# A change to a kernel

A Trainium2 kernel in Tile. Each change is traced through the code before it is run; then its result is given, and at the end why.

## The inputs

From the reference program:

~~~python
D_MODEL = 1024
BATCH = 1
SEQ = 256
DEPTH = 1
PLE_DIM = 256
D_FF = 2816
FFN_RES_WEIGHT = 0.5
NORM_EPS = 1e-6
Q_BLOCK = 128
MLA_HEADS = 8
MLA_NOPE = 64
MLA_ROPE = 32
MLA_QK = MLA_NOPE + MLA_ROPE
MLA_V = 64
Q_LORA = 384
KV_LORA = 256
ROPE_BASE = 10000.0
SB_HEADS = 8
SB_HEAD_DIM = 64
SB_WIDTH = SB_HEADS * SB_HEAD_DIM
MLA_WIDTH = MLA_HEADS * MLA_V
COL_CQ = Q_LORA
COL_CKV = KV_LORA
COL_KROPE = MLA_ROPE
COL_SB = 3 * SB_WIDTH
COL_GATES = 2 * D_MODEL
IN_COLS = COL_CQ + COL_CKV + COL_KROPE + COL_SB + COL_GATES
SPLITS = list(np.cumsum([COL_CQ, COL_CKV, COL_KROPE, COL_SB])[:])
CHUNK = 64
EPS = 1e-6
N_HEADS = 16
N_KV_HEADS = 4
HEAD_DIM = 64
ROPE_DIM = HEAD_DIM // 4
ROPE_THETA = 500000.0
IDX_HEADS = 8
IDX_DIM = 64
TOPK_MAX = 256
SSD_D_INNER = 2 * D_MODEL
SSD_HEAD_DIM = 64
SSD_HEADS = SSD_D_INNER // SSD_HEAD_DIM
SSD_GROUPS = 4
SSD_STATE = 128
SSD_CONV = 4
SSD_XBC = SSD_D_INNER + 2 * SSD_GROUPS * SSD_STATE
N_EXPERT_GROUPS = 4
EXPERTS_PER_GROUP = 8
def setup_inputs(seed=0):
    out = dict(first_inputs(seed))
    for name, value in second_inputs(seed + 1).items():
        if name != "x":
            out[name + "_2"] = value
    return out
def setup_inputs(seed=0):
    import zlib
    import numpy as np
    out = dict(_drawn_inputs(seed))
    spreads = {}
    factors = {'ffn1_norm': 2.852,
     'mix_norm': 2.894,
     'q_latent_norm': 5.7,
     'kv_latent_norm': 4.305,
     'q_head_norm': 6.384,
     'k_head_norm': 5.091,
     'ffn2_norm': 3.634,
     'ple_norm': 45.32,
     'q_norm_2': 41.453,
     'k_norm_2': 45.699,
     'idx_k_norm_2': 15.123,
     'conv_b_2': 3.037,
     'ssd_norm_2': 26.608,
     'b_route_group_2': 31.72,
     'b_route_expert_2': 32.536,
     'd_skip_2': 2.889,
     'ffn_norm_2': 8.0}
    for name, (base, spread) in spreads.items():
        noise = np.random.default_rng([zlib.crc32(name.encode()), seed]).standard_normal(out[name].shape)
        drawn = base * np.exp(spread * noise) if base else spread * noise
        out[name] = __import__('jax').numpy.asarray(drawn.astype(out[name].dtype))
    for name, factor in factors.items():
        out[name] = (out[name] * factor).astype(out[name].dtype)
    return out
~~~

## The kernel

This version passes the check below. Parts that the changes do not touch are left out, as marked.

~~~python
import itertools
import math
from contextlib import ExitStack, nullcontext
import numpy as np
import concourse.bass as bass
import concourse.tile as tile
from concourse import mybir
from concourse.masks import make_identity
from concourse._compat import with_exitstack
F32 = mybir.dt.float32
FR = mybir.dt.float32r
BF = mybir.dt.bfloat16
# ... lines 13 to 17 left out
T = 256
D = 1024
DFF = 2816
# ... lines 21 to 25 left out
DEFQ = 3
DEF1 = 2
DEFX = 3
ORD = "z0 q0 x4 z1 x5 z2 x0 z3"
BT = 1
HP = 0
PAUSE = 2
CAP, FAR = 32, 1024
# ... lines 34 to 41 stand in the diff
        return self.l[k // self.per][:, k % self.per, t * 128:(t + 1) * 128]
@with_exitstack
def tile_blocks(ctx, tc, a, out):
    nc = tc.nc
    V, S, G, PE = nc.vector, nc.scalar, nc.gpsimd, nc.tensor
    keep = tc.keep_in_program_order
    cp = ctx.enter_context(tc.tile_pool(name="consts", bufs=1))
    wp = ctx.enter_context(tc.tile_pool(name="weights", bufs=4))
    hp = ctx.enter_context(tc.tile_pool(name="heap", bufs=1))
    sp = ctx.enter_context(tc.tile_pool(name="small", bufs=8))
    pp = ctx.enter_context(tc.tile_pool(name="psum", bufs=1, space=PSUM))
    ctx.enter_context(tc.manual_schedule(engines={mybir.EngineType.Pool}))
    NB = {"b4": 25, "b2": 7, "b1": 8}
    count = [0]
# ... lines 56 to 60 left out
    def heap(shape, dt=F32, name="x"):
        n = int(np.prod(shape[1:])) * (2 if dt == BF else 4)
        tag = "b1" if n <= 1024 else "b2" if n <= 2048 else "b4"
        assert n <= 4096
        return hp.tile(shape, dt, tag=tag, name=uid(name), bufs=NB[tag])
    def small(shape, dt=F32, name="s"):
        n = int(np.prod(shape[1:])) * 4
        assert n <= 256
        tag, bufs = ("sm", 48) if n <= 64 else ("md", 7)
        return sp.tile(shape, dt, tag=tag, name=uid(name), bufs=bufs)
    BANKS = {"mm": 3, "o": 1, "at": 2, "tp": 2}
    def mm(shape=(128, 512), tag="mm"):
        return pp.tile(list(shape), F32, tag=tag, name=uid(tag), bufs=BANKS[tag])
    def tp():
        return pp.tile([128, 4, 128], F32, tag="tp", name=uid("tp"), bufs=2)
    def at(shape):
        return pp.tile(list(shape), F32, tag="at", name=uid("at"), bufs=2)
    def bc(ap, shape):
        return ap.to_broadcast(shape)
# ... lines 80 to 96 left out
    def row_bcast(ap, n, name, pool=None, eng=G):
        t = (pool or cp).tile([128, n], F32, name=name) if pool is None else heap([128, n], name=name)
        eng.dma_start(t, bass.AP(tensor=ap.tensor, offset=ap.offset, ap=[[0, 128], [1, n]]))
# ... lines 100 to 104 left out
        G.tensor_tensor(out=r0, in0=ms, in1=phalf[:, :n], op=ALU.pow)
        u = small([128, n], name="u")
        V.scalar_tensor_tensor(u, r0, -0.5, r0, op0=ALU.mult, op1=ALU.mult)
        V.tensor_tensor(u, u, ms, op=ALU.mult)
        r = small([128, n], name=name)
        V.scalar_tensor_tensor(r, u, 1.5, r0, op0=ALU.add, op1=ALU.mult)
        return r
    def new_split(kc, name, width=T):
# ... lines 113 to 134 stand in the diff
            n = shape[0] // 2
            halves.pop()
            nc.sync.dma_start(raw[:, :n], src[:, :n])
            nc.sync.dma_start(raw[:, n:], src[:, n:])
        elif isinstance(src, list):
            for p, c, part in src:
                nc.sync.dma_start(raw[p, c], part)
        else:
            nc.sync.dma_start(raw, src)
        return split_w([cut(raw) for cut in cuts])
    def split_w(parts):
        res = []
        for part in parts:
            hi = wp.tile(list(part.shape), FR, tag="w4", name=uid("hi"), bufs=10)
            lo = wp.tile(list(part.shape), FR, tag="w4", name=uid("lo"), bufs=10)
            first = pins.pop() if pins else lambda x: x
            first(S.copy(hi, part))
            first(V.tensor_tensor(lo, part, hi.bitcast(F32), op=ALU.subtract))
            res.append((hi, lo))
        return res
    def load_rows(w, k0, kc, n0, nw, rows=None):
        step = 1 if nw > 512 else 2
        starts = list(range(0, kc, step))
        got = load_w((rows or w_src)(w, k0, kc, n0, nw), [kc, nw],
                     [lambda raw, c=c: raw[:, c:min(c + step, kc), :] for c in starts])
        return [(hi, lo, k0 + c, min(step, kc - c)) for (hi, lo), c in zip(got, starts)]
    def w_src(w, k0, kc, n0, nw):
        return w[k0 * 128:(k0 + kc) * 128, n0:n0 + nw].rearrange("(c p) n -> p c n", p=128)
    def mm3(ps, xh, xl, wh, wl, first, last):
        PE.matmul(ps, xh, wh, start=first, stop=False)
        PE.matmul(ps, xh, wl, start=False, stop=False)
        PE.matmul(ps, xl, wh, start=False, stop=last)
    late = []
    def defer(fn, n=DEF):
        if n:
            late.append([n, fn])
        else:
            fn()
    def tick():
        for e in late:
            e[0] -= 1
        while late and late[0][0] <= 0:
            late.pop(0)[1]()
# ... lines 178 to 180 left out
    def gemm(sx, w, KC, blocks, consume, tag="mm", rows=None):
        for bi, (n0, nw) in enumerate(blocks):
            ps = [mm((128, nw), tag if isinstance(tag, str) else tag[bi]) for _ in range(2)]
            for k0 in range(0, KC, 4):
                kc = min(4, KC - k0)
                for hi, lo, c0, m in load_rows(w, k0, kc, n0, nw, rows):
                    for t in range(2):
                        for c in range(m):
                            k = c0 + c
                            mm3(ps[t], sx.hi(k, t), sx.lo(k, t), hi[:, c, :], lo[:, c, :], k == 0, k == KC - 1)
                    if c0 + m == KC:
                        for t in range(2):
                            consume(t, bi, n0, nw, ps[t])
                    tick()
                    yield True
    def gemm_f(sx, w, KC, n0, nw, consume, tag="mm"):
        nf = nw // 128
        ps = [mm(tag=tag) for _ in range((nf + 1) // 2)]
        for k0 in range(0, KC, 4):
# ... lines 200 to 213 stand in the diff
                        consume(i, n, p.rearrange("p (i t) -> p i t", i=2)[:, :n, :])
                tick()
                yield True
    def gemm_out(sx, w, KC, consume, done, late=4, between=None):
        ps = [[mm(), mm()], [mm(), mm(tag="o")]]
        def part(t, hi, lo, k):
            for nb in range(2):
                c = slice(nb * 512, nb * 512 + 512)
                mm3(ps[t][nb], sx.hi(k, t), sx.lo(k, t), hi[:, 0, c], lo[:, 0, c], k == 0, k == KC - 1)
        pend = []
        for k0 in range(0, KC, 2):
            for hi, lo, k, _ in load_rows(w, k0, min(2, KC - k0), 0, D):
                if k < KC - late:
                    for t in range(2):
                        part(t, hi, lo, k)
                    tick()
                    yield True
                else:
                    pend.append((hi, lo, k))
        for t in range(2):
            for p in pend:
                part(t, *p)
            for nb in range(2):
                consume(t, nb, ps[t][nb])
# ... lines 238 to 241 left out
            yield True
    def run(steps):
        for _ in steps:
            pass
        flush()
    def weave(main, other, ratio):
        due = 0.0
        for _ in main:
            due += ratio
            while due >= 1.0:
                due -= 1.0
                next(other, None)
    class Prep:
        def __init__(self, gain, name, normal=False):
            self.src, self.name, self.normal, self.x = gain, name, normal, None
            self.r, self.hg = [None, None], [None, None]
        def load(self, eng=G):
            self.gain = row_bcast(self.src, D, "gain", hp, eng)
# ... lines 260 to 266 stand in the diff
            halves = [slice(0, 512), slice(512, 1024)]
            if not self.normal:
                for i, c in enumerate(halves):
                    V.tensor_tensor(hg[:, c], h[:, c], self.gain[:, c], op=ALU.mult)
                    split_T(hg[:, c], self.x, t, 4 * i, 4, later)
            for i, c in enumerate(halves):
                S.activation(junk[:, c], h[:, c], AF.Square, accum_out=ss[:, i:i + 1])
            V.tensor_tensor(ss[:, 0:1], ss[:, 0:1], ss[:, 1:2], op=ALU.add)
            r = self.r[t] = rstd(ss[:, 0:1], 1, D)
            if self.normal:
                for i, c in enumerate(halves):
                    V.scalar_tensor_tensor(hg[:, c], h[:, c], r, self.gain[:, c], op0=ALU.mult, op1=ALU.mult)
                    split_T(hg[:, c], self.x, t, 4 * i, 4)
    def residual(h, weight, done, into=None):
        hn = into or [None, None]
        def consume(t, nb, ps):
            if nb == 0 and not into:
                hn[t] = heap([128, D], name="h")
            c = slice(nb * 512, nb * 512 + 512)
            V.scalar_tensor_tensor(hn[t][:, c], ps, weight[t], h[t][:, c], op0=ALU.mult, op1=ALU.add)
        done.load()
        return hn, consume, lambda t: done.feed(t, hn[t])
    def by_token(r):
        d = heap([128, 256], name="diag")
        p = at((128, 256))
        for t in range(2):
            V.tensor_scalar(d[:, t * 128:(t + 1) * 128], ident, r[t], -1.0, op0=ALU.mult, op1=ALU.mult)
        PE.matmul(p, neg_one, d, start=True, stop=True)
        row = heap([128, 256], name="rowr")
        S.copy(row, p)
        return row
    def ffn(h, px, w_in, w_out, done, between=None):
        sx, r = px.x, px.r
        gx = new_split(22, "gx")
        row = None
        rh = [small([128, 1], name="rh") for _ in range(2)]
        for n0 in range(0, DFF, 512):
            nw = min(512, DFF - n0)
            sa = [None, None]
            def on_a(i, n, ps):
                sa[i] = heap([128, n, 256], name="sa")
                V.tensor_tensor(sa[i], ps, bc(row[:, None, :], [128, n, 256]), op=ALU.mult)
                S.activation(sa[i], sa[i], AF.Silu)
            def on_b(i, n, ps):
                k = n0 // 128 + 2 * i
                V.tensor_tensor(sa[i], ps, sa[i], op=ALU.mult)
                hi, lo = [z[k // 4][:, k % 4:k % 4 + n, :] for z in (gx.h, gx.l)]
                S.copy(hi, sa[i])
                V.tensor_tensor(lo, sa[i], hi.bitcast(F32), op=ALU.subtract)
            ga = gemm_f(sx, w_in, 8, n0, nw, on_a)
            if row is None:
                next(ga)
                next(ga)
                row = by_token(r)
                for t in range(2):
                    V.tensor_scalar(rh[t], r[t], 0.5, None, op0=ALU.mult)
            run(ga)
            run(gemm_f(sx, w_in, 8, DFF + n0, nw, on_b, "at"))
        hn, consume, fin = residual(h, rh, done)
        run(gemm_out(gx, w_out, 22, consume, fin, between=between))
        return hn
    def rope_tables():
        inv = cp.tile([128, 16], F32, name="inv")
        G.dma_start(inv, bass.AP(tensor=a["c_inv"].tensor, offset=a["c_inv"].offset, ap=[[0, 128], [1, 16]]))
        pos_i = cp.tile([128, 2], I32, name="pos_i")
        G.dma_start(pos_i, bass.AP(tensor=a["positions"].tensor, offset=a["positions"].offset, ap=[[1, 128], [128, 2]]))
        yield
        pos = cp.tile([128, 2], F32, name="pos")
        keep(V.tensor_copy(pos, pos_i))
# ... lines 336 to 343 left out
        rest = 2 * math.pi
        for _ in range(5):
            e = math.floor(math.log2(rest)) - 7
            piece = math.floor(rest / 2.0 ** e) * 2.0 ** e
            rest -= piece
# ... lines 349 to 351 left out
        V.tensor_tensor(a1, a1, n, op=ALU.add)
# ... lines 353 to 360 left out
        yield cs, sn
    def rope(x, cs, sn, nh, half, eng=None):
# ... lines 363 to 365 left out
        cb = bc(cs[:, None, :, :], [128, nh, 2, half])
# ... lines 367 to 369 left out
        for j in range(2):
            E.tensor_tensor(t2[:, :, j, :], xa[:, :, 1 - j, :], bc(sn[:, None, j, :], [128, nh, half]), op=ALU.mult)
        E.tensor_tensor(xa, t1, t2, op=ALU.add)
    def to_T(src, dst, n, width):
        for j in range(0, n, 4):
            m = min(4, n - j)
            p = tp()
            for c in range(m):
                PE.transpose(p[:width, c, :], src[:, (j + c) * width:(j + c + 1) * width], ident)
            S.copy(dst[:width, j:j + m, :], p[:width, :m, :])
    def attention(units):
# ... lines 381 to 383 left out
        def products(js):
            for j in js:
                u, gi = flat[j]
                n, nk = len(u["groups"][gi]), u["t"] + 1
                banks[j] = at((128, n, nk * 128))
# ... lines 389 to 393 left out
            for j in js:
                m0, mask = flat[j][0]["mask"]()
                PE.matmul(banks[j][:, :, m0:], ident_b, bc(mask[:, None, :], [128, n, nk * 128 - m0]), start=False, stop=True)
# ... lines 397 to 420 left out
        def turn(j):
# ... lines 422 to 424 left out
            p = tp()
# ... lines 426 to 431 left out
        def values(j):
# ... lines 433 to 435 left out
            if gi == 0:
                u["po"] = mm((128, 4, 128), "o")
            last = gi == len(u["groups"]) - 1
            for i in range(0, len(heads), 2):
                for kt in range(nk):
                    for c in range(2):
                        hd = heads[i + c]
                        col, chunk = u["place"](hd)
                        PE.matmul(u["po"][col * 64:col * 64 + 64, chunk, :], u["value"](kt, hd), pt[:, (i + c) * nk + kt, :],
                                  start=(gi == 0 and i == 0 and kt == 0), stop=(last and i == len(heads) - 2 and kt == nk - 1))
            if last:
# ... lines 447 to 453 left out
                dst, k0 = u["out"]
                hi, lo = [z[k0 // 4][:, :, u["t"] * 128:u["t"] * 128 + 128] for z in (dst.h, dst.l)]
# ... lines 456 to 471 left out
    def mixer1(h, px, consts, done, before=None, between=None):
        g_ql, g_kvl, g_qh, g_kh, cs, sn = consts
        w_in = a["w_in"]
        sx, r = px.x, px.r
# ... lines 476 to 497 left out
        row = [by_token(r)]
# ... lines 499 to 523 left out
        def on_kv(t, bi, n0, nw, ps):
            src = ps.rearrange("p (h j d) -> p h j d", h=4, j=2)
# ... lines 526 to 549 left out
        def sb(i):
# ... lines 551 to 561 left out
        def stick():
# ... lines 563 to 565 left out
            def products(hd):
                j, halves = hd // 2, (slice(0, 64), slice(64, 128))
                both = state[hd], state[hd + 1] = [at((128, 384)) for _ in range(2)]
# ... lines 569 to 593 left out
            def values(hd):
# ... lines 595 to 603 left out
                if i == 1:
                    hi, lo = [z[0][:, g * 2:g * 2 + 2, :] for z in (ox["sb"].h, ox["sb"].l)]
# ... lines 606 to 643 left out
        hn, consume, fin = residual(h, (0.5, 0.5), done)
# ... lines 645 to 648 left out
    def ple_proj():
        pw = [heap([128, D], name="pw") for _ in range(2)]
        px = new_split(2, "p")
# ... lines 652 to 676 left out
        V.tensor_reduce(out=top, in_=eq, axis=AX.X, op=ALU.max)
        oh = small([128, n], name="oh")
        V.tensor_scalar(oh, eq, top, None, op0=ALU.is_equal)
# ... lines 680 to 705 left out
        keep(V.tensor_reduce(out=mine, in_=eq.rearrange("p a h -> p h a"), axis=AX.X, op=ALU.add))
        row16, kind = small([128, 16], name="row16"), small([128, 4], name="kind")
        V.tensor_reduce(out=row16, in_=eq, axis=AX.X, op=ALU.add)
        V.tensor_reduce(out=kind, in_=row16.rearrange("p (g k) -> p k g", k=4), axis=AX.X, op=ALU.add)
# ... lines 710 to 716 left out
        V.tensor_reduce(out=sgn[:, 5:], in_=row16.rearrange("p (g k) -> p g k", k=4), axis=AX.X, op=ALU.add)
# ... lines 718 to 724 left out
        for c0, n0, n in ((0, 2048, 72), (72, 7240, 32)):
# ... lines 726 to 729 left out
        V.tensor_tensor(wl, wn, wh.bitcast(F32), op=ALU.subtract)
        yield cs2, sn2, g_q, g_k, g_ik, b_dt, a_neg, d_row, tri, upper, m_later, mine, sgn, cw, wh, wl
    def block2(x, px, consts, done):
        w_in = a["w_in_2"]
        cs2, sn2, g_q, g_k, g_ik, b_dt, a_neg, d_row, tri, upper, m_later, mine, sgn, cw, wh, wl = consts
        sx = px.x
# ... lines 736 to 759 left out
        def heads_of(ps, n, gain, dst):
            V.tensor_tensor(dst, ps.rearrange("p (h d) -> p h d", d=64), bc(gain[:, None, :], [128, n, 64]), op=ALU.mult)
# ... lines 762 to 766 left out
        def on_kv(t, bi, n0, nw, ps):
            S.copy(v2[t].rearrange("p h d -> p (h d)"), ps[:, 256:])
# ... lines 769 to 772 left out
            V.tensor_tensor(kd, bc(k[:, :, None, :], [128, 4, 2, 64]), bc(rh[:, :, None, None], [128, 4, 2, 64]), op=ALU.mult)
            defer(lambda: to_T(kd.rearrange("p h j d -> p (h j d)"), kT2[:, :, tok(t)], 4, 128), DEFK)
        sc_q = [small([128, 16], name="scq") for _ in range(2)]
        def on_q(t, bi, n0, nw, ps):
# ... lines 777 to 784 left out
        def choose():
            score = [heap([128, (t + 1) * 128], name="score") for t in range(2)]
            for t in range(2):
# ... lines 788 to 790 left out
                for gi, heads in enumerate(groups):
                    if gi % 2 == 0:
                        both = [at((128, n, nk)) for _ in range(2)]
                        for i in range(n):
                            for j in range(2):
                                hd = groups[gi + j][i]
                                pr = slice(hd % 2 * 64, hd % 2 * 64 + 64)
                                PE.matmul(both[j][:, i, :], iqT[pr, hd // 2, tok(t)], ikT[pr, 0, :nk], start=(i == 0), stop=(i == n - 1))
                    ps = both[gi % 2]
# ... lines 800 to 806 left out
                    yield True
                V.memset(score[t][:64, nk - 64:], NEG)
            for _ in range(8):
# ... lines 810 to 814 left out
                yield True
# ... lines 816 to 818 left out
        oax = new_split(8, "oatt")
        def dsa_unit(t, half):
            n = 4 if t == 0 else 2
            nk = (t + 1) * 128
            def score(hd):
                pr = slice(hd % 2 * 64, hd % 2 * 64 + 64)
                return qT2[half][pr, hd % 8 // 2, tok(t)], kT2[pr, hd // 4, :nk]
            def widen(wide, inv):
                for b in range(2):
                    G.tensor_copy(wide.rearrange("p (c b) d -> p c b d", b=2)[:, :, b, :].rearrange("p (g a) d -> p g a d", a=2),
                                  bc(inv.rearrange("p (g b a) -> p g b a", b=2, a=2)[:, :, b, :, None], [128, 2, 2, 64]))
# ... lines 830 to 836 left out
        def conv_pair(pre, f0):
            ps = heap([128, 2, 256], name="pre")
            S.copy(ps, pre)
            y = heap([128, 2, 256], name="conv")
            for i in range(2):
                f = f0 + i
                S.activation(y[:, i, :], ps[:, i, :], AF.Identity, bias=cw[:, 4, f:f + 1], scale=cw[:, 3, f:f + 1])
                for j in range(1, 4):
                    V.scalar_tensor_tensor(y[:, i, j:], ps[:, i, :T - j], cw[:, 3 - j, f:f + 1], y[:, i, j:],
# ... lines 846 to 853 left out
            def turn():
                p = tp()
                for t in range(2):
                    for i in range(2):
                        PE.transpose(p[:, 2 * t + i, :], y[:, i, tok(t)], ident)
                g, c = f0 // 4, f0 % 4 * 128
                S.copy(xs[g][:, :, c:c + 256], p.rearrange("p (t i) d -> p t (i d)", t=2))
            defer(turn, DEFX)
        def xbc(b):
            n0 = 4168 + 512 * b
            ps = [mm() for _ in range(2)]
            for k0 in (0, 4):
# ... lines 866 to 878 stand in the diff
                    tick()
                    yield True
        dtx = small([128, 2, 32], name="dtx")
        dt = small([128, 2, 32], name="dt")
        da = small([128, 2, 32], name="da")
        def narrow():
            for t in range(2):
                ps = at((128, 104))
                for k in range(8):
                    mm3(ps, sx.hi(k, t), sx.lo(k, t), wh[:, k, :], wl[:, k, :], k == 0, k == 7)
                on_ik(t, ps)
                V.tensor_tensor(dtx[:, t, :], ps[:, 72:], b_dt, op=ALU.add)
                yield True
        dec = small([128, 2, 32], name="dec")
        seg = {}
        def sums():
            odd, alt, own, other, minus = [sgn[:, i:i + 1] for i in range(5)]
            rep = heap([128, 2, 4, 4, 8], name="rep")
            for t in range(2):
                V.tensor_copy(rep[:, t], bc(da[:, t, :].rearrange("p (g h) -> p g h", g=4)[:, :, None, :], [128, 4, 4, 8]))
            ps = at((128, 256))
            for t in range(2):
                PE.matmul(ps[:, tok(t)], rep[:, t].rearrange("p g k h -> p (g k h)"), tri, start=(t == 0), stop=(t == 1))
            hi, part = heap([128, 256], FR, name="cshi"), heap([128, 256], name="cspart")
            S.copy(hi, ps)
            S.activation(part, ps, AF.Identity, scale=odd)
            x = heap([128, 256], FR, name="cs")
            V.scalar_tensor_tensor(x, hi.bitcast(F32), alt, part, op0=ALU.mult, op1=ALU.add)
            V.tensor_scalar(part, x.bitcast(F32), own, other, op0=ALU.mult, op1=ALU.add)
            V.tensor_scalar(x, x.bitcast(F32), minus, own, op0=ALU.mult, op1=ALU.add)
            left = seg["left"] = heap([128, 4, 256], FR, name="left")
            V.tensor_tensor(left, bc(x.bitcast(F32)[:, None, :], [128, 4, 256]), bc(sgn[:, 5:, None], [128, 4, 256]), op=ALU.mult)
            for t in range(2):
                right = seg[t] = heap([128, 8, 128], FR, name="right")
                V.tensor_tensor(right, bc(part[:, None, tok(t)], [128, 8, 128]), bc(mine[:, :, None], [128, 8, 128]), op=ALU.mult)
        def steps():
# ... lines 915 to 927 left out
            V.tensor_tensor(da, dt, bc(a_neg[:, None, :], [128, 2, 32]), op=ALU.mult)
            sums()
            pe_ = at((128, 2, 32))
# ... lines 931 to 934 left out
        def overlaps():
            cbm, cbo = heap([128, 4, 2, 128], name="cbm"), heap([128, 4, 128], name="cbo")
            for g in range(4):
                ps = at((128, 3, 128))
                for i, (tb, tc_) in enumerate(((0, 0), (1, 1), (0, 1))):
                    PE.matmul(ps[:, i, :], bT[:, g, tok(tb)], cT[:, g, tok(tc_)], start=(i == 0), stop=(i == 2))
                V.tensor_tensor(cbm[:, g], ps[:, :2, :], bc(tri[:, None, :], [128, 2, 128]), op=ALU.mult)
                S.copy(cbo[:, g, :], ps[:, 2, :])
            state["cb"] = cbm, cbo
        def weights(g, t):
            hs = slice(g * 8, g * 8 + 8)
            M = heap([128, 8, 128], name="M")
            for i in range(2):
                h4 = slice(4 * i, 4 * i + 4)
                ps = at((128, 4, 128))
                PE.matmul(ps, seg["left"][:, g, tok(t)], seg[t][:, h4, :], start=True, stop=False)
                PE.matmul(ps, ident_b, bc(m_later[:, None, :], [128, 4, 128]), start=False, stop=True)
                S.activation(M[:, h4, :], ps, AF.Exp)
                V.tensor_tensor(M[:, h4, :], M[:, h4, :], bc(state["cb"][0][:, g, None, t, :], [128, 4, 128]), op=ALU.mult)
# ... lines 954 to 957 left out
            V.tensor_tensor(xdt, xv, bc(dt[:, t, hs, None], [128, 8, 64]), op=ALU.mult)
            V.tensor_tensor(ys[g][:, t], xv, bc(d_row[:, hs, None], [128, 8, 64]), op=ALU.mult)
            state[g, t] = M, xdt
            if t == 0:
                xw = state[g] = heap([128, 8, 64], name="xw")
                V.tensor_tensor(xw, xdt, bc(dec[:, 0, hs, None], [128, 8, 64]), op=ALU.mult)
        def take(g, t):
            hs = slice(g * 8, g * 8 + 8)
            M, xdt = state[g, t]
            y = ys[g][:, t]
            if t == 1:
                pof = at((128, 8, 64))
                PE.matmul(pof, state["cb"][1][:, g, :], state[g], start=True, stop=True)
                yo = heap([128, 8, 64], name="yo")
                V.tensor_tensor(yo, pof, bc(dec[:, 1, hs, None], [128, 8, 64]), op=ALU.mult)
                V.tensor_tensor(y, y, yo, op=ALU.add)
            py = mm((128, 8, 64), "o")
            for i in range(8):
                for c in (slice(0, 64), slice(64, 128)):
                    PE.matmul(py[c, i, :], M[:, i, c], xdt[:, i, :], start=(i == 0), stop=(i == 7))
            V.tensor_tensor(y, py, y, op=ALU.add)
        def ssd():
            units = [(g, t) for g in range(4) for t in range(2)]
            for j in range(10):
                if j < 8:
                    g, t = units[j]
                    if g and t == 0:
                        run(xb[g])
                    weights(g, t)
                    yield True
                if 1 <= j < 9:
                    take(*units[j - 1])
                    yield True
                if j >= 2:
                    gated(*units[j - 2])
                    yield True
        def gated(g, t):
            if t == 0:
                run(z[g])
# ... lines 997 to 1055 left out
        hn, consume, fin = residual(x, (0.5, 0.5), done, x)
# ... lines 1057 to 1062 left out
        G.iota(rev, pattern=[[-1, 8]], base=8, channel_multiplier=0, allow_small_or_imprecise_dtypes=True)
        slots = cp.tile([128, 128], F32, name="slots")
        G.iota(slots, pattern=[[1, 128]], base=0, channel_multiplier=0, allow_small_or_imprecise_dtypes=True)
        marks = cp.tile([128, CAP], F32, name="marks")
        G.iota(marks, pattern=[[1, CAP]], base=-FAR, channel_multiplier=0, allow_small_or_imprecise_dtypes=True)
        before = select_mask(BF, "before", (1.0, 0.0), ALU.is_gt, 0, -1, 1)
# ... lines 1069 to 1083 left out
        for nm, c0, n in (("b_route_group_2", 0, 4), ("b_route_expert_2", 4, 32)):
# ... lines 1085 to 1097 left out
    def moe_loads():
        def places():
            n = AHEAD
            while True:
# ... lines 1102 to 1107 left out
                for _ in range(10):
                    yield wp.tile([128, 1024], F32, tag="w4", name=uid("wq"), bufs=10)
                n = AGAIN
        place = places()
        for q, what in moe_order():
            for nm in NAMES[:2] if what == "gu" else NAMES[2:]:
                for half in range(2):
                    for e in range(4 * q, 4 * q + 4):
                        w = next(place)
                        if (q, what) == (7, "d"):
                            src = a[nm][e // 8][e % 8].rearrange("(p r) f -> p r f", p=128)
                            keep(nc.sync.dma_start(w.rearrange("p (r f) -> p r f", r=2), src[:, :, half * 512:half * 512 + 512]))
                        else:
                            src = rows_of(a[nm][e // 8][e % 8], what)
                            keep(nc.sync.dma_start(w, src[half] if what == "gu" else src[:, half * 1024:half * 1024 + 1024]))
                        yield w
    class Route:
        def __init__(self, consts):
            self.consts = consts
            self.hi, self.lo, self.sel, self.mark, self.cw, self.P = [[None, None] for _ in range(6)]
        def load(self):
            wr, g_col = self.consts[6:8]
            V.tensor_tensor(wr, wr, bc(g_col[:, :, None], [128, 8, 36]), op=ALU.mult)
# ... lines 1131 to 1164 left out
        def gather(self, g, tags):
# ... lines 1166 to 1169 left out
            def part(k, t, parts=(0, 1)):
                if ps[k // 2] is None:
                    ps[k // 2] = mm((128, 2, 256))
                P[t] = self.P[t].rearrange("p e s -> p (e s)")
                pin = keep if tags[0] and k + t == 0 else lambda x: x
                for i in parts:
                    src = (self.hi, self.lo)[i]
                    pin(PE.matmul(ps[k // 2][:, k % 2, :], src[t][k], P[t],
                                  start=(k % 2 + t + i == 0), stop=(k % 2 + t + i == 3)))
# ... lines 1179 to 1201 left out
        def choose(self, t, lg, then):
# ... lines 1203 to 1217 left out
            rest = heap([128, 32], name="rest")
# ... lines 1219 to 1241 left out
    def moe(x, px, loads):
        rev, slots, marks, before, ones, pick, _, _, g_exp, _ = px.consts
# ... lines 1244 to 1265 left out
        def gate_up(q):
# ... lines 1267 to 1282 left out
            sa = heap([128, 256], name="sa")
# ... lines 1284 to 1288 left out
        def spread(y, permT, c, store):
# ... lines 1290 to 1292 left out
            for t in range(2):
                ps = mm(tag=("o", "mm")[t])
# ... lines 1295 to 1299 left out
        def down(q):
            p = tp()
# ... lines 1302 to 1308 left out
            cols = [slice(0, 512), slice(512, 1024)]
            slot = lambda j: slice(CAP * j, CAP * j + CAP)
            if q == 7:
                for nb in range(2):
                    y = mm()
# ... lines 1314 to 1320 left out
            y = [mm() for _ in range(2)]
# ... lines 1322 to 1328 left out
        for q, what in moe_order():
            if what == "gu":
                gate_up(q)
                if q % 2 == 1 and q < 7:
                    for t in range(2):
                        px.perm(t, q // 2 + 1)
                    groups[q // 2 + 1] = next(px.gather(q // 2 + 1, (None,) * 4))
            else:
                down(q)
        cnt = at((128, 32))
# ... lines 1339 to 1342 left out
        V.tensor_reduce(out=num[:, 32:], in_=num[:, :32], axis=AX.X, op=ALU.max)
        num_i = cp.tile([128, 33], I32, name="num_i")
        V.tensor_copy(num_i, num)
        most = nc.values_load(num_i[0:1, 32:33], min_val=0, max_val=T)
        with tc.If(most > CAP):
# ... lines 1348 to 1350 left out
            with tc.For_i(0, 32, 1) as e:
                here = nc.values_load(num_i[0:1, bass.ds(e, 1)], min_val=0, max_val=T)
                with tc.If(here > CAP):
# ... lines 1354 to 1360 left out
                    for base in (CAP, CAP + 128):
                        P2 = heap([128, 2, 128], FR, name="perm2")
                        PT2 = heap([128, 2, 128], FR, name="permT2")
                        at2 = small([128, 2], name="at2")
                        V.tensor_scalar(at2, mine[:, :, 0], float(FAR - base), None, op0=ALU.add)
                        p = tp()
# ... lines 1367 to 1370 left out
                        cps = at((128, 2))
# ... lines 1372 to 1376 left out
                        x2 = heap([128, 8, 128], name="x2")
                        for k0 in (0, 4):
                            ps = mm((128, 4, 128))
                            for j in range(4):
                                k = k0 + j
                                for t in range(2):
                                    for i, src in enumerate((px.hi, px.lo)):
                                        PE.matmul(ps[:, j], src[t][k], P2[:, t, :],
                                                  start=(j + t + i == 0), stop=(j + t + i == 5))
                            V.tensor_tensor(x2[:, k0:k0 + 4, :], ps, bc(g_exp[:, k0:k0 + 4, None], [128, 4, 128]), op=ALU.mult)
                        pg = mm(tag="at")
                        for n, w in enumerate((w_gate, w_up)):
                            raw = wp.tile([128, 2048], F32, tag="raw", name=uid("raw"), bufs=4)
                            nc.sync.dma_start(raw.rearrange("p (h f) -> p h f", h=2), rows_of(w).rearrange("h p f -> p h f"))
                            for k in range(8):
                                PE.matmul(pg[:, n * 256:n * 256 + 256], x2[:, k, :], raw[:, k * 256:k * 256 + 256],
                                          start=(n + k == 0), stop=(n + k == 8))
                        sa, act = heap([128, 256], name="sa"), heap([128, 256], name="act")
                        S.activation(sa, pg[:, :256], AF.Silu, scale=cg2[:, 1:2])
                        V.scalar_tensor_tensor(act, pg[:, 256:], cg2[:, 0:1], sa, op0=ALU.mult, op1=ALU.mult)
                        p = tp()
# ... lines 1398 to 1402 left out
                        nc.sync.dma_start(raw.rearrange("p (c d) -> p c d", c=2), w_down.rearrange("(c p) d -> p c d", p=128))
                        for nb in range(2):
                            y = mm()
                            for c in range(2):
                                PE.matmul(y, aT[:, c, :], raw[:, c * 1024 + nb * 512:c * 1024 + nb * 512 + 512],
                                          start=(c == 0), stop=(c == 1))
                            spread(y, lambda t: PT2[:, t, :], slice(nb * 512, nb * 512 + 512), False)
            for t in range(2):
                nc.sync.dma_start(out[t * 128:(t + 1) * 128, :], acc[t])
    h = [heap([128, D], name="h") for _ in range(2)]
    nc.sync.dma_start(h[0], a["x"][:128, :])
    p1 = Prep(a["ffn1_norm"], "x1").load(S)
    nc.sync.dma_start(h[1], a["x"][128:, :])
    lows = []
    for t in range(2):
        p1.feed(t, h[t], lows)
    for low in lows:
        low()
    first = mixer1_consts()
    next(first)
    made = []
    nxt = Prep(a["mix_norm"], "xm")
    h = ffn(h, p1, a["ffn1_w_in"], a["ffn1_w_out"], nxt, lambda: made.append(next(first)))
    px, nxt = nxt, Prep(a["ffn2_norm"], "x2")
    if BT:
        proj = []
        h = mixer1(h, px, made[0], nxt, lambda: proj.extend(ple_proj()), lambda: next(proj[1]))
    else:
        h = mixer1(h, px, made[0], nxt)
    consts, consts3 = block2_consts(), moe_consts()
    next(consts)
    pw, proj = proj if BT else ple_proj()
    px, nxt = nxt, Prep(a["ple_norm"], "xp")
    made = []
    def between():
        run(proj)
        next(consts)
    h = ffn(h, px, a["ffn2_w_in"], a["ffn2_w_out"], nxt, between)
    px, nxt = nxt, Prep(a["attn_norm_2"], "xa", True)
    h = ple(h, px, pw, nxt, lambda: made.append(next(consts)))
    px, nxt = nxt, Route(consts3)
    h, loads = block2(h, px, made[0], nxt)
    moe(h, nxt, loads)
_SHAPES = {}
def kernel(**inputs):
# ... lines 1448 to 1451 left out
    def given(name, v):
        arrays[f"in_{name}_dram"] = v
        aps[name] = nc.dram_tensor(f"in_{name}_dram", v.shape, mybir.dt.from_np(v.dtype), kind="ExternalInput").ap()
    for name, v in inputs.items():
        v = np.ascontiguousarray(v)
        while v.ndim > 1 and v.shape[0] == 1:
            v = v.reshape(v.shape[1:])
# ... lines 1459 to 1461 left out
    ang = np.arange(T, dtype=np.float32)[:, None] * inv2.astype(np.float32)[None, :]
    given("c_cos2", np.concatenate([np.cos(ang), np.cos(ang)], axis=1).astype(np.float32))
    given("c_sin2", np.concatenate([-np.sin(ang), np.sin(ang)], axis=1).astype(np.float32))
    out = nc.dram_tensor("out_0_dram", (T, D), F32, kind="ExternalOutput").ap()
# ... lines 1466 to 1468 left out
    return r.results[0]["out_0_dram"].reshape(1, T, D)
~~~

## The check

Each version is built for the chip and then run in the instruction-level simulator with its race detector on. The run must end, and the outputs must be finite and agree with the reference within bounds. A version can fail by a data race, a semaphore race, a deadlock, NaN or inf, wrong values, a read of memory that it has not written, or a refusal by the build. The simulator fills memory that was never written with NaN and refuses most reads of bytes that still belong to an earlier tile. Tile gives a tile its slot at its first write; tiles of one tag take their slots in the order in which the code first writes them, while other ready work may be reordered; a deadlock over slots is found when the kernel is built.

## Change 1, to the kernel above

~~~diff
--- before.py
+++ after.py
@@ -34,8 +34,8 @@
 AHEAD, AGAIN = 14, 12
 W_QKV, W_MLA, W_MIX, W_TOP, W_DSA, W_SSD = 2,.36,.5,.7,.7,2
 class Split:
-    def __init__(self, hi, lo):
-        self.h, self.l, self.per = hi, lo, hi[0].shape[1]
+    def __init__(self, hi, lo, both=None):
+        self.h, self.l, self.per, self.both = hi, lo, hi[0].shape[1], both
     def hi(self, k, t):
         return self.h[k // self.per][:, k % self.per, t * 128:(t + 1) * 128]
     def lo(self, k, t):
@@ -113,22 +113,36 @@
         per = 1024 // width
         mk = lambda s: [heap([128, min(per, kc - i), width], FR, name=f"{name}{s}") for i in range(0, kc, per)]
         return Split(mk("h"), mk("l"))
+    def new_pairs(kc, name):
+        both = [heap([128, 2, 2, T], FR, name=name) for i in range(0, kc, 2)]
+        return Split([z[:, 0] for z in both], [z[:, 1] for z in both], both)
     def split_T(src, sx, t, k0, n, later=None):
         for j in range(0, n, 4):
             m = min(4, n - j)
             p = at((128, 4, 128)) if later is not None and t else tp()
             for c in range(m):
                 PE.transpose(p[:, c, :], src[:, (j + c) * 128:(j + c + 1) * 128], ident)
-            k = k0 + j
-            f = k % sx.per
-            hi = sx.h[k // sx.per][:, f:f + m, t * 128:(t + 1) * 128]
-            lo = sx.l[k // sx.per][:, f:f + m, t * 128:(t + 1) * 128]
-            S.copy(hi, p[:, :m, :])
-            rest = lambda lo=lo, hi=hi, p=p, m=m: V.tensor_tensor(lo, p[:, :m, :], hi.bitcast(F32), op=ALU.subtract)
-            if later is None:
-                rest()
-            else:
-                later.append(rest)
+            for c in range(0, m, sx.per):
+                w = min(m - c, sx.per)
+                k = k0 + j + c
+                f = k % sx.per
+                hi = sx.h[k // sx.per][:, f:f + w, t * 128:(t + 1) * 128]
+                lo = sx.l[k // sx.per][:, f:f + w, t * 128:(t + 1) * 128]
+                q = p[:, c:c + w, :]
+                S.copy(hi, q)
+                rest = lambda lo=lo, hi=hi, q=q: V.tensor_tensor(lo, q, hi.bitcast(F32), op=ALU.subtract)
+                if later is None:
+                    rest()
+                else:
+                    later.append(rest)
+    def by_feature(o, sx, k, hi, lo, first, last):
+        both = sx.both[k // 2][:, :, k % 2, :]
+        if k == 0:
+            PE.matmul(o, hi, both[:, 0, :], start=first, stop=False)
+            PE.matmul(o, hi, both[:, 1, :], start=False, stop=False)
+        else:
+            PE.matmul(bc(o[:, None, :], [128, 2, T]), hi, both, start=False, stop=False)
+        PE.matmul(o, lo, both[:, 0, :], start=False, stop=last)
     def load_w(src, shape, cuts):
         raw = wp.tile([128] + shape, F32, tag="raw", name=uid("raw"), bufs=4)
         if halves:
@@ -200,14 +214,11 @@
             for hi, lo, c0, m in load_rows(w, k0, min(4, KC - k0), n0, nw):
                 for c in range(m):
                     k = c0 + c
-                    xh, xl = sx.h[k // 4][:, k % 4, :], sx.l[k // 4][:, k % 4, :]
                     for f in range(nf):
                         o = ps[f // 2][:, f % 2 * 256:f % 2 * 256 + 256]
                         s = slice(f * 128, f * 128 + 128)
                         end = k == KC - 1 and (f % 2 == 1 or f == nf - 1)
-                        PE.matmul(o, hi[:, c, s], xh, start=(k == 0 and f % 2 == 0), stop=False)
-                        PE.matmul(o, hi[:, c, s], xl, start=False, stop=False)
-                        PE.matmul(o, lo[:, c, s], xh, start=False, stop=end)
+                        by_feature(o, sx, k, hi[:, c, s], lo[:, c, s], k == 0 and f % 2 == 0, end)
                 if c0 + m == KC:
                     for i, p in enumerate(ps):
                         n = min(2, nf - 2 * i)
@@ -260,7 +271,7 @@
             return self
         def feed(self, t, h, later=None):
             if self.x is None:
-                self.x = new_split(8, self.name)
+                self.x = new_pairs(8, self.name)
             ss = small([128, 2], name="ss")
             junk = heap([128, D], BF, name="junk")
             hg = self.hg[t] = heap([128, D], name="hg")
@@ -866,13 +877,10 @@
                 for hi, lo, c0, m in load_rows(w_in, k0, 4, n0, 512):
                     for c in range(m):
                         k = c0 + c
-                        xh, xl = sx.h[k // 4][:, k % 4, :], sx.l[k // 4][:, k % 4, :]
                         for f in range(4):
                             o = ps[f // 2][:, f % 2 * 256:f % 2 * 256 + 256]
                             s = slice(f * 128, f * 128 + 128)
-                            PE.matmul(o, hi[:, c, s], xh, start=(k == 0 and f % 2 == 0), stop=False)
-                            PE.matmul(o, hi[:, c, s], xl, start=False, stop=False)
-                            PE.matmul(o, lo[:, c, s], xh, start=False, stop=(k == 7 and f % 2 == 1))
+                            by_feature(o, sx, k, hi[:, c, s], lo[:, c, s], k == 0 and f % 2 == 0, k == 7 and f % 2 == 1)
                     if c0 + m == 8:
                         for i in range(2):
                             conv_pair(ps[i].rearrange("p (i t) -> p i t", i=2), 4 * b + 2 * i)
~~~

### Trace

1. The hunks, in order.
- `Split.__init__` gains a field `both`; no buffer.
- `new_pairs(kc, name)`: heap tiles `[128, 2, 2, T]` FR, axes (hi/lo, chunk, token). `h` is `z[:, 0]`, `l` is `z[:, 1]`. Tag by size.
- `split_T`: the ScalarE copy and the VectorE subtract are cut into pieces of `sx.per` chunks; PSUM tiles `tp`/`at` as before.
- `by_feature`: for `k == 0` three matmuls; otherwise one matmul with moving operand `both` `[128, 2, 256]` into `bc(o[:, None, :], [128, 2, T])`, then the `lo` matmul.
- `gemm_f`: the three matmuls become `by_feature`; banks `mm`/`at`.
- `Prep.feed`: `new_split(8, ...)` becomes `new_pairs(8, ...)`.
- `xbc`: as `gemm_f`; banks `mm`.

2. Space and slots. A pair tile holds 2·2·256·4 = 4096 bytes per partition, so `assert n <= 4096` holds and the tag is `b4`; `kc = 8` gives 4 tiles. The old `new_split(8)` had `per = 1024 // 256 = 4`: 2 hi and 2 lo tiles of 4·256·4 = 4096 bytes, also 4 tiles of `b4`. `NB["b4"]` stays 25. Can the timing of the slots close a cycle? All four tiles are now first written by `S.copy(hi, q)` at `t = 0`, two per half. Before, with `later` set, the lo tiles were first written only at `low()`. That path is the first `Prep` only, where `h[0]`, `h[1]`, `gain`, two `hg` and four pairs make 9 of 25. In the other `Prep`s the first half takes 2 tiles and the second half 2, as before. The release shifts only inside the last GEMM that reads the tiles. The count is unchanged.

3. `per` is `hi[0].shape[1]`; `z[:, 0]` has shape `[128, 2, 256]`, so `per = 2`. `sx.hi(k, t)` gives `h[k // 2][:, k % 2, tok]`: k = 0 is tile 0 chunk 0, k = 5 tile 2 chunk 1, k = 7 tile 3 chunk 1. `gemm`, `gemm_out` and `narrow` read through these methods and follow the new layout.

4. `split_T(hg[:, c], self.x, t, 4 * i, 4, later)`: j = 0, m = 4, c = 0 and 2, w = 2, f = 0. For i = 0, k = 0 and 2 write tiles 0 and 1; for i = 1, k = 4 and 6 write tiles 2 and 3. Chunk c of `p` lands at k0 + c. Both t fill their 128 tokens, hi by `S.copy`, lo by the subtract, so all 4096 bytes of each tile are written before the first GEMM. The lambda binds `lo`, `hi`, `q` as defaults, so the deferred calls keep their own slices. For a `new_split` operand with `per = 4` the loop runs once with w = m, the old slices. For a caller with another width the piece starts at f = k % per as before; those callers are left out.

5. PSUM in `split_T`. The sequence on one bank is now ScalarE read of chunks 0–1, VectorE read of 0–1, ScalarE read of 2–3, VectorE read of 2–3. The Trainium skill, PSUM — Partial Sum Buffer, states that two engines on one bank and quadrant collide even when both only read different columns. Does the second copy overlap the first subtract? Both access the same pool tile `p`, no `tile_critical` surrounds them, and `manual_schedule` names only Pool, so Tile serialises the pair by bank. With `later`, t = 0 holds 2 `tp` tiles and t = 1 holds 2 `at` tiles, against `bufs=2` each; the transposes per tile are unchanged. Closed.

6. Does every `sx` reaching `by_feature` have `both`? In `ffn`, `sx = px.x` and in `block2`, `sx = px.x`, both from `Prep.feed`. `gx` goes to `gemm_out`, `oax` to `gemm`, and both to `z[k // 4]` or `z[k0 // 4]` slices of a `new_split`, untouched. The calls inside `mixer1` and `ple` are left out. `sx.both[k // 2][:, :, k % 2, :]` is hi of chunk k at elements (k % 2)·256 and lo at 512 + (k % 2)·256: k = 3 reads tile 1, elements 256–511 and 768–1023. That is the old `xh` then `xl`, in FR, in bounds.

7. Written-bits at `k == 0`, bank `ps[0]`. f = 0: `start=True` clears the bits of the whole bank and writes columns 0–255; the next two add. f = 1: `start=False` on clear bits overwrites columns 256–511, then two add. That is why k = 0 keeps the split form. For the last block of `ffn`, nw = 2816 − 2560 = 256, nf = 2, one bank, the same pattern. After k = 0 every bit under `o` is set.

8. The merged matmul, k = 1 to 7. The moving operand has 2·256 = 512 elements, within 128×512. The output pattern has step 0, count 2, then step 1, count 256: 512 writes onto 256 fp32 columns of one bank, partitions from dim 0. The same PSUM page states that a matmul without `first_mm` adds element by element where the bit is set. Column n then receives hi·xh at stream position n and hi·xl at position 256 + n; the sum with `lo`·xh gives the old three terms. `stop` stays on the `lo` matmul, with the old conditions. Is an output that names each element twice legal and summed twice? The Trainium skill does not say. The passing code uses `bc` on a matmul only for the moving operand, so it gives no evidence. This stays open on two sides: the builder may refuse a step-0 output, or the second write may replace the first.

9. Size of the loss if the second write replaced the first: each merged matmul, k = 1 to 7, would add only hi·xl, the small residue, and drop hi·xh, so the FFN and `xbc` outputs would be far off, though finite. If the first were kept, only the correction term would be lost. The printed lines meet the one stated condition for adding, the set bits of step 7.

10. Neighbours on TensorE. The Trainium skill, TensorE: Matmul & The Clock Gate, states that matmuls start and end in program order, so the `lo` matmul lands after the merged one. All use K = 128, no row tiles. The removed lines carried no explicit waits; the consumers `on_a`, `on_b` and `conv_pair` read `ps` after its last writer through Tile's tracking, and the broadcast view covers the same bytes as `o`.

11. Weighing. Slots, indices, first writes and bank ordering close on printed lines. No fault is certain. The riskiest new access is `PE.matmul(bc(o[:, None, :], [128, 2, T]), hi, both, start=False, ...)`; what closes the accumulation is the branch `if k == 0:`, which sets every bit first. A refusal by the build ranks first among possible failures, wrong values second; neither follows from the printed lines. The forecast is a pass.

Verdict before the run: it passes the check (chance of passing: 62 in 100).

### Result

The version was refused by the build.

~~~text
AssertionError: Matmult output 0 (mm_42_202): the access pattern [[512, 128], [0, 2], [1, 256]] ([step, count] pairs, steps in elements) names some elements more than once. No semaphore wait can go between two writes of one instruction, and bass does not define which of them stays (an accumulating DMA loses additions). Name each element once, or split the instruction into several, each waiting for the one before to complete.
  line 1433, in tile_blocks: h = ffn(h, p1, a["ffn1_w_in"], a["ffn1_w_out"], nxt, lambda: made.append(next(first)))
  line 329, in ffn: next(ga)
  line 221, in gemm_f: by_feature(o, sx, k, hi[:, c, s], lo[:, c, s], k == 0 and f % 2 == 0, end)
  line 144, in by_feature: PE.matmul(bc(o[:, None, :], [128, 2, T]), hi, both, start=False, stop=False)
~~~

## Why change 1 failed

Another version passed the same check. Against the failing version (the hunks that bear on the fault; 5 others are left out):

~~~diff
--- before.py
+++ after.py
@@ -135,14 +138,6 @@
                     rest()
                 else:
                     later.append(rest)
-    def by_feature(o, sx, k, hi, lo, first, last):
-        both = sx.both[k // 2][:, :, k % 2, :]
-        if k == 0:
-            PE.matmul(o, hi, both[:, 0, :], start=first, stop=False)
-            PE.matmul(o, hi, both[:, 1, :], start=False, stop=False)
-        else:
-            PE.matmul(bc(o[:, None, :], [128, 2, T]), hi, both, start=False, stop=False)
-        PE.matmul(o, lo, both[:, 0, :], start=False, stop=last)
     def load_w(src, shape, cuts):
         raw = wp.tile([128] + shape, F32, tag="raw", name=uid("raw"), bufs=4)
         if halves:
@@ -214,15 +209,34 @@
             for hi, lo, c0, m in load_rows(w, k0, min(4, KC - k0), n0, nw):
                 for c in range(m):
                     k = c0 + c
+                    xh, xl = sx.hi(k), sx.lo(k)
                     for f in range(nf):
                         o = ps[f // 2][:, f % 2 * 256:f % 2 * 256 + 256]
                         s = slice(f * 128, f * 128 + 128)
                         end = k == KC - 1 and (f % 2 == 1 or f == nf - 1)
-                        by_feature(o, sx, k, hi[:, c, s], lo[:, c, s], k == 0 and f % 2 == 0, end)
+                        PE.matmul(o, hi[:, c, s], xh, start=(k == 0 and f % 2 == 0), stop=False)
+                        PE.matmul(o, hi[:, c, s], xl, start=False, stop=False)
+                        PE.matmul(o, lo[:, c, s], xh, start=False, stop=end)
                 if c0 + m == KC:
                     for i, p in enumerate(ps):
                         n = min(2, nf - 2 * i)
                         consume(i, n, p.rearrange("p (i t) -> p i t", i=2)[:, :n, :])
+                tick()
+                yield True
+    def gemm_sums(sx, w, KC, n0, nw, consume, tags):
+        nf = nw // 128
+        ps = [mm((128, 2, T), tags[f]) for f in range(nf)]
+        for k0 in range(0, KC, 4):
+            for hi, lo, c0, m in load_rows(w, k0, min(4, KC - k0), n0, nw):
+                for c in range(m):
+                    k = c0 + c
+                    for f in range(nf):
+                        s = slice(f * 128, f * 128 + 128)
+                        PE.matmul(ps[f], hi[:, c, s], sx.both[k // 2][:, :, k % 2, :], start=(k == 0), stop=False)
+                        PE.matmul(ps[f][:, 1, :], lo[:, c, s], sx.hi(k), start=False, stop=(k == KC - 1))
+                if c0 + m == KC:
+                    for f in range(nf):
+                        consume(f, ps[f])
                 tick()
                 yield True
     def gemm_out(sx, w, KC, consume, done, late=4, between=None):
@@ -314,17 +328,29 @@
         for n0 in range(0, DFF, 512):
             nw = min(512, DFF - n0)
             sa = [None, None]
-            def on_a(i, n, ps):
-                sa[i] = heap([128, n, 256], name="sa")
-                V.tensor_tensor(sa[i], ps, bc(row[:, None, :], [128, n, 256]), op=ALU.mult)
-                S.activation(sa[i], sa[i], AF.Silu)
-            def on_b(i, n, ps):
-                k = n0 // 128 + 2 * i
-                V.tensor_tensor(sa[i], ps, sa[i], op=ALU.mult)
-                hi, lo = [z[k // 4][:, k % 4:k % 4 + n, :] for z in (gx.h, gx.l)]
-                S.copy(hi, sa[i])
-                V.tensor_tensor(lo, sa[i], hi.bitcast(F32), op=ALU.subtract)
-            ga = gemm_f(sx, w_in, 8, n0, nw, on_a)
+            def whole(f, ps, name):
+                if f % 2 == 0:
+                    both[name] = heap([128, 2, 256], name=name)
+                o = both[name][:, f % 2, :]
+                S.copy(o, ps[:, 1, :])
+                V.tensor_tensor(o, ps[:, 0, :], o, op=ALU.add)
+                return both[name] if f % 2 else None
+            def on_a(f, ps):
+                s = whole(f, ps, "sa")
+                if s is not None:
+                    V.tensor_tensor(s, s, bc(row[:, None, :], [128, 2, 256]), op=ALU.mult)
+                    S.activation(s, s, AF.Silu)
+                    sa[f // 2] = s
+            def on_b(f, ps):
+                s = whole(f, ps, "sb")
+                if s is not None:
+                    V.tensor_tensor(s, s, sa[f // 2], op=ALU.mult)
+                    k = n0 // 128 + f - 1
+                    hi, lo = [z[k // 4][:, k % 4:k % 4 + 2, :] for z in (gx.h, gx.l)]
+                    S.copy(hi, s)
+                    V.tensor_tensor(lo, s, hi.bitcast(F32), op=ALU.subtract)
+            both = {}
+            ga = gemm_sums(sx, w_in, 8, n0, nw, on_a, ("mm", "mm", "mm", "o"))
             if row is None:
                 next(ga)
                 next(ga)
@@ -877,10 +903,13 @@
                 for hi, lo, c0, m in load_rows(w_in, k0, 4, n0, 512):
                     for c in range(m):
                         k = c0 + c
+                        xh, xl = sx.hi(k), sx.lo(k)
                         for f in range(4):
                             o = ps[f // 2][:, f % 2 * 256:f % 2 * 256 + 256]
                             s = slice(f * 128, f * 128 + 128)
-                            by_feature(o, sx, k, hi[:, c, s], lo[:, c, s], k == 0 and f % 2 == 0, k == 7 and f % 2 == 1)
+                            PE.matmul(o, hi[:, c, s], xh, start=(k == 0 and f % 2 == 0), stop=False)
+                            PE.matmul(o, hi[:, c, s], xl, start=False, stop=False)
+                            PE.matmul(o, lo[:, c, s], xh, start=False, stop=(k == 7 and f % 2 == 1))
                     if c0 + m == 8:
                         for i in range(2):
                             conv_pair(ps[i].rearrange("p (i t) -> p i t", i=2), 4 * b + 2 * i)
~~~

The build stops at the first merged matmul: `k = 1`, `f = 0`, in the first `ffn`, reached through `next(ga)`. There `by_feature` issues `PE.matmul(bc(o[:, None, :], [128, 2, T]), hi, both, start=False, stop=False)`. The broadcast lowers to `[[512, 128], [0, 2], [1, 256]]`: step 0 with count 2 makes 512 writes onto 256 columns, so each element is named twice.

The deciding rule comes from the message: an instruction's output names each element once, because no wait can go between two writes of one instruction and which write stays is undefined. The Trainium skill, DMA: Bandwidth & Descriptors, states this for DMA destinations and allows a repeating source. In the printed passing lines a matmul takes `bc` only as moving operand, a read.

The repair is a cure. It deletes `by_feature` and restores the three separate matmuls in `gemm_f` and `xbc`. For `ffn`, `gemm_sums` keeps the 512-column moving operand but writes `ps[f]` of shape `(128, 2, T)`: 512 distinct fp32 columns, one bank per `f`. `whole` then adds the halves with `S.copy(o, ps[:, 1, :])` and `V.tensor_tensor(o, ps[:, 0, :], o, op=ALU.add)`. The build refuses the version with `by_feature`, so no program of it exists and nothing reaches a chip.

The trace in hindsight. Step 8 reached the faulty operand, counted "512 writes onto 256 fp32 columns" and left open that "the builder may refuse a step-0 output". Step 11 went wrong: "what closes the accumulation is the branch `if k == 0:`, which sets every bit first". Set bits decide whether a matmul adds to what an earlier matmul left. The trace assumed, unchecked, that they also cover two writes of one instruction to one element, and forecast a pass over an open question of legality. The same assumption stands in step 8, "the sum with `lo`·xh gives the old three terms", and in step 9's "one stated condition for adding": the message leaves undefined which write stays. Step 11's "neither follows from the printed lines" is false for the refusal, which comes from the printed `bc(o[:, None, :], [128, 2, T])` output.

The printed code showed the risk: `bc` stood on a matmul output for the first time. The DMA rule above names this pattern, step 0 with a count above 1, as unsafe for a destination. That should have ranked refusal above a pass. Step 9's wrong values were not run. The counts of steps 2 to 7 stand.

To carry over. When a change merges accumulating matmuls by broadcasting the output, write out the output's [step, count] pairs: a step of 0 with a count above 1 names elements twice, and the build refuses it whatever the written-bits hold. Each product of one matmul needs its own PSUM columns.
